# A change to a kernel

A Trainium2 kernel in Tile for eight cores. Each change is traced through the code before it is run; then its result is given, and at the end why.

## The inputs

From the reference program:

~~~python
D_MODEL = 2048
BATCH = 1
SEQ = 256
DEPTH = 1
D_FF = 5632
A_HEADS = 8
A_HEAD_DIM = 128
Q_LORA = 512
KV_LORA = 256
IDX_HEADS = 16
IDX_DIM = 128
TOPK_MAX = 256
Q_BLOCK = 128
B_HEADS = 8
B_HEAD_DIM = 128
CONV_WIDTH = 4
CHUNK = 64
B_WIDTH = B_HEADS * B_HEAD_DIM
D_MIX = A_HEADS * A_HEAD_DIM + B_WIDTH
IN_SPLITS = (Q_LORA, KV_LORA, IDX_DIM, IDX_HEADS, B_WIDTH, B_WIDTH, B_WIDTH, B_WIDTH, B_HEADS, B_HEADS)
D_IN = sum(IN_SPLITS)
DEEPNORM_ALPHA = (2.0 * DEPTH) ** 0.25
DEEPNORM_BETA = (8.0 * DEPTH) ** -0.25
EPS = 1e-6
kernel_name = 'hybrid_dsa_gdn_macaron_block'
~~~

The reference program's inputs, by name, type and shape, before any split over the cores:

~~~text
x: bfloat16 [1, 256, 2048]
ffn1_w_gate: bfloat16 [1, 2048, 5632]
ffn1_w_up: bfloat16 [1, 2048, 5632]
ffn1_w_down: bfloat16 [1, 5632, 2048]
ln1_g: bfloat16 [1, 2048]
ln1_b: bfloat16 [1, 2048]
w_in: bfloat16 [1, 2048, 5024]
q_norm_g: bfloat16 [1, 512]
kv_norm_g: bfloat16 [1, 256]
w_uq: bfloat16 [1, 512, 8, 128]
w_uk: bfloat16 [1, 8, 128, 256]
w_uv: bfloat16 [1, 8, 256, 128]
w_q_idx: bfloat16 [1, 512, 2048]
k_idx_ln_g: bfloat16 [1, 128]
k_idx_ln_b: bfloat16 [1, 128]
conv_w: bfloat16 [1, 4, 3072]
a_log: bfloat16 [1, 8]
dt_bias: bfloat16 [1, 8]
o_norm_g: bfloat16 [1, 128]
w_out: bfloat16 [1, 2048, 2048]
ln2_g: bfloat16 [1, 2048]
ln2_b: bfloat16 [1, 2048]
ffn2_w_gate: bfloat16 [1, 2048, 5632]
ffn2_w_up: bfloat16 [1, 2048, 5632]
ffn2_w_down: bfloat16 [1, 5632, 2048]
ln3_g: bfloat16 [1, 2048]
ln3_b: bfloat16 [1, 2048]
~~~

## The kernel

This version passes the check below. Parts that the changes do not touch are left out, as marked.

~~~python
from concourse import mybir
import concourse.bass as bass
A8 = ("core_a", "core_b", "hbm")
BF = mybir.dt.bfloat16
F32 = mybir.dt.float32
I32 = mybir.dt.int32
ALU = mybir.AluOpType
ACTF = mybir.ActivationFunctionType
AX = mybir.AxisListType
GROUPS = [list(range(8))]
ALPHA = 2.0 ** 0.25
EPS = 1e-6
# ... lines 13 to 26 left out
def kernel(tc, ins, outs):
    nc = tc.nc
    V, S, P, T, Q = nc.vector, nc.scalar, nc.gpsimd, nc.tensor, nc.sync
    with (
        tc.sbuf_pool(name="wp", bufs=1) as wp,
        tc.sbuf_pool(name="cp", bufs=1) as cp,
        tc.sbuf_pool(name="ar", bufs=1) as ar,
        tc.sbuf_pool(name="r1", bufs=1) as r1,
        tc.sbuf_pool(name="rot", bufs=2) as rot,
        tc.psum_pool(name="ps", bufs=1) as pp,
    ):
        def psA(shape, dt=F32, name="psa"):
            return pp.tile(shape, dt, name=name, tag="A", bufs=3)
        def psG(shape, dt=F32, name="psg"):
            return pp.tile(shape, dt, name=name, tag="G", bufs=3)
        def psB(shape, dt=F32, name="psb"):
            return pp.tile(shape, dt, name=name, tag="B", bufs=2)
        class Arena:
            def __init__(self):
                self.at = 0
                self.off = {}
            def tile(self, shape, dt, name, at=None, tag=None):
                n = 1
                for v in shape[1:]:
                    n *= v
                n = (n * (2 if dt == BF else 4) + 31) // 32 * 32
                if at is None:
                    o = self.at
                    self.at += n
                else:
                    o = at if isinstance(at, int) else self.off[at]
                self.off[name] = o
                return ar.tile(shape, dt, name=name, tag=name, offset=o)
        ap = Arena()
        hhs = [ap.tile([128, 6, 2, 256], BF, "hh1"), None]
        zzs = [ap.tile([128, 4, 2, 128], F32, "zz1"), None, None]
        hT = ap.tile([128, 8, 16, 32], BF, "hT")
        h1 = ap.tile([128, 16, 32], F32, "h1")
        h2 = ap.tile([128, 16, 32], F32, "h2")
        kva = ap.tile([128, 8, 3, 32], F32, name="kva")
        oaa = ap.tile([128, 8, 256], BF, name="oaa")
        oba = ap.tile([128, 8, 256], BF, name="oba")
        md = ap.tile([128, 8, 64], F32, name="md")
        STAGE = ap.at
        class Comm:
            def __init__(self, *outs):
                self.cm = tc.collective(replica_groups=GROUPS, shared_outs=list(outs), sems=len(outs))
                self.cc = self.cm.__enter__()
                self.sems = list(self.cc.sems)
            def _go(self, dst, src, **kw):
                r = self.sems.pop(0)
                inc = self.cc.remote_dma_broadcast_einops(dst, src, remote_sem=r, **kw)
                self.cc.wait_inc(r, inc, acquire=[dst])
                if not self.sems:
                    self.cm.__exit__(None, None, None)
            def a2a(self, dst, src):
                self._go(dst, src, rearrange="R p S f -> S p R f")
            def allgather(self, dst, src):
                self._go(dst, src, repeat="R p f -> S p R f")
# ... lines 86 to 88 left out
        def load(depth=2, after=None, **kw):
            d = Q.dma_start(**kw)
            if after is not None:
                tc.add_manual_dep(d.ins, after.ins.name, SYNC, reason="load gate")
            if depth and len(inflight) >= depth:
                tc.add_manual_dep(d.ins, inflight[-depth].ins.name, SYNC, reason="load depth")
            inflight.append(d)
            return d
        wz = cp.tile([128, 512], BF, name="wz")
        P.memset(wz[:], 0.0)
        def warm(n, ps_new=None):
            pz_ = (ps_new or psG)([128, 512], name="wps")
            for _ in range(n):
                tc.keep_in_program_order(T.matmul(pz_[:], wz[:, 0:128], wz[:], start=True, stop=True))
        pid_q = Q.partition_id()
        pid_v = V.partition_id()
        xtok = ap.tile([128, 2, 2048], BF, name="xtok")
        xv = ins["x"][0].rearrange("(i p) d -> p i d", p=128)
        S.preload_act_table_set("silu_and_others")
        for c in range(8):
            S.dma_start(out=xtok[:, :, c * 256:(c + 1) * 256], in_=xv[:, :, c * 256:(c + 1) * 256])
        def ffn_weights(pref, dup, depth):
            wx = r1.tile([128, 16, 768], BF, name=pref + "wx", tag=pref + "wx", offset=0)
            wy = [r1.tile([128, 4, 640], BF, name=f"{pref}wy{c}", tag=f"{pref}wy{c}", offset=24576 + 5120 * c) for c in range(4)]
            wd = r1.tile([128, 6, 2048], BF, name=pref + "wd", tag=pref + "wd", offset=45568)
            sg, su = [ins[pref + n][0].rearrange("(k p) f -> p k f", p=128) for n in ("_w_gate", "_w_up")]
            def ld_x(kc, part, k0=0, k1=4):
                ks = slice(kc * 4 + k0, kc * 4 + k1)
                if part:
                    load(depth, out=wx[:, ks, 448:768], in_=su[:, ks, 384:704])
                else:
                    load(depth, out=wx[:, ks, 0:448], in_=sg[:, ks, 0:448])
            def ld_y(kc, part, k0=0, k1=4):
                ks = slice(kc * 4 + k0, kc * 4 + k1)
                if part:
                    load(depth, out=wy[kc][:, k0:k1, 0:256], in_=sg[:, ks, 448:704])
                else:
                    load(depth, out=wy[kc][:, k0:k1, 256:640], in_=su[:, ks, 0:384])
            dsrc = ins[pref + "_w_down"][0]
            def ld_d(c, gate=None):
                cs = slice(c * 512, (c + 1) * 512)
                load(depth, gate, out=wd[:, 0:3, cs], in_=dsrc[0:384, cs].rearrange("(k p) f -> p k f", p=128))
                load(depth, gate, out=wd[:, 3:5, cs], in_=dsrc[448:704, cs].rearrange("(k p) f -> p k f", p=128))
                load(depth, gate, out=wd[0:64, 5, cs], in_=dsrc[384:448, cs])
                if dup:
                    load(depth, gate, out=wd[64:128, 5, cs], in_=dsrc[384:448, cs])
            q4 = range(4)
            if dup:
# ... lines 137 to 139 left out
                for part in range(2):
                    for kc in range(1 - part, 4):
                        ld_x(kc, part)
                        ld_y(kc, part)
                for c in q4:
                    ld_d(c)
            else:
                for kc in q4:
                    ld_x(kc, 0)
                    ld_x(kc, 1)
                for kc in q4:
                    ld_y(kc, 0)
                    ld_y(kc, 1)
                return wx, wy, wd, lambda gate: [ld_d(c, gate) for c in q4]
            return wx, wy, wd
# ... lines 155 to 158 left out
        P.iota(dxi[:], pattern=[[1, 128]], base=0, channel_multiplier=-1)
        dx = ap.tile([128, 128], F32, name="dx")
        V.tensor_copy(dx[:], dxi[:])
        idf = cp.tile([128, 128], F32, name="idf")
        V.tensor_scalar(idf[:], dx[:], 0.0, None, ALU.is_equal)
        idb = cp.tile([128, 128], BF, name="idb")
        V.tensor_copy(idb[:], idf[:])
# ... lines 166 to 168 left out
        for kp in range(8):
            pt = psB([128, 2, 256], BF, name="xtp")
            for kk in range(2):
                k = kp * 2 + kk
                for i in range(2):
                    T.transpose(pt[:, kk, i * 128:(i + 1) * 128], xtok[:, i, k * 128:(k + 1) * 128], idb[:])
# ... lines 175 to 190 left out
        S.dma_start(out=alog[:], in_=ins["a_log"][:, :].to_broadcast([128, 1]))
        dtb = cp.tile([128, 1], BF, name="dtb")
        S.dma_start(out=dtb[:], in_=ins["dt_bias"][:, :].to_broadcast([128, 1]))
# ... lines 194 to 274 left out
        def vcol(nm):
            r, n = vrow[nm]
            return vT[:, r:r + n]
# ... lines 278 to 281 left out
        def ffn(w, rhs, hl, emit, ks=tuple(range(16))):
            wx, wy, wd = w
# ... lines 284 to 318 left out
            for c in range(4):
                for b in range(2):
                    ps = psB([128, 2, 256], name="dn")
                    for kk in range(2):
                        dt = c * 4 + b * 2 + kk
                        ds = slice(dt * 128, (dt + 1) * 128)
# ... lines 325 to 352 left out
        def ln_finish(zz, pst, g, b, epst, dests, wide=False):
# ... lines 354 to 359 left out
            var = rot.tile([128, 32], F32, name="var")
            V.tensor_tensor(var[:], mu, mu, ALU.mult)
            V.tensor_tensor(var[:], st[:, 1, :], var[:], ALU.subtract)
            rs = rot.tile([128, 32], F32, name="rs")
            S.activation(rs[:], var[:], ACTF.Ln, bias=epst[:])
            S.activation(rs[:], rs[:], ACTF.Exp, scale=-0.5)
            u = rot.tile([128, 4, 4, 32], F32, name="zg", bufs=1)
            zc = zz[:, :, 0, :].rearrange("p c (q t) -> p c q t", q=4)
            def vec_(v, q0, q1, c0, c1):
                return v.rearrange("p (c q) -> p c q", q=4)[:, c0:c1, q0:q1].unsqueeze(3).to_broadcast([128, c1 - c0, q1 - q0, 32])
            def tok(v, q0, q1, c0, c1):
                return v.unsqueeze(1).unsqueeze(1).to_broadcast([128, c1 - c0, q1 - q0, 32])
            order = tc.manual_schedule(engines={mybir.EngineType.DVE, mybir.EngineType.Pool})
            order.__enter__()
            for q0, q1, out, then in dests:
                for eng, c0, c1 in ((P, 0, 1), (V, 1, 4)):
                    a = (q0, q1, c0, c1)
                    uu = u[:, c0:c1, q0:q1, :]
                    eng.tensor_tensor(uu, zc[:, c0:c1, q0:q1, :], tok(mu, *a), ALU.subtract)
                    eng.tensor_tensor(uu, uu, vec_(g, *a), ALU.mult)
                    eng.tensor_tensor(uu, uu, tok(rs[:], *a), ALU.mult)
                    eng.tensor_tensor(out[:, c0:c1], uu, vec_(b, *a), ALU.add)
# ... lines 382 to 384 left out
        def ln_full(h, u, b):
            return V.tensor_tensor(h, u[:].rearrange("p c q t -> p (c q) t"), b.unsqueeze(2).to_broadcast([128, 16, 32]), ALU.add)
        zz1 = zzs[0]
        def chunk_bufs(dt, srcs, dsts, pre):
            ss, dd = [], []
            for i, (c, q0, q1) in enumerate(CHUNKS):
                ss.append(ap.tile([128, 8, q1 - q0, 32], dt, f"{pre}s{i}", at=srcs[i]))
                dd.append(ap.tile([128, 8, (q1 - q0) * 32], dt, f"{pre}d{i}", at=dsts[i]))
            return ss, dd
        def emitter(cm, ss, dd, zz, res, pst, stats):
            def emit(c, b, ps):
                i = c if c < 3 else 3 + b
                src, dst = ss[i], dd[i]
                q0, q1 = CHUNKS[i][1:]
                o = b * 2 - q0
                S.copy(src[:, :, o:o + 2, :].rearrange("p s k t -> p k s t"), ps[:].rearrange("p k (s t) -> p k s t", s=8))
                if b * 2 + 2 < q1:
                    return
                cm.a2a(dst[:], src[:].rearrange("p s k t -> p s (k t)"))
                red = rot.tile([128, 128], F32, name="red")
                n = (q1 - q0) * 32
                V.tensor_reduce(red[:, 0:n], dst[:].rearrange("p r f -> p f r"), AX.X, ALU.add)
                V.scalar_tensor_tensor(zz[:, c, 0, q0 * 32:q1 * 32], res[:, c * 4 + q0:c * 4 + q1, :].rearrange("p k t -> p (k t)"), 2.0 * ALPHA,
                                       red[:, 0:n], ALU.mult, ALU.add)
                stats(zz, i, pst)
            return emit
        t0, t1, t2 = ap.off["xtok"], ap.off["trl"], ap.off["xT"]
        rss, rsd = chunk_bufs(F32, (t2, t2 + 4096, t2, t2 + 4096, t2 + 6144), (t1, t1 + 4096, t0, t0 + 4096, t0 + 6144), "rs")
        cm1 = Comm(*[t[:] for t in rsd], hT[:].rearrange("p r k t -> p r (k t)"))
        pst1 = psA([128, 2, 128], name="pst1")
        emit1 = emitter(cm1, rss, rsd, zz1, xo, pst1, ln_chunk)
        ffn(f1, lambda k: xT[:, k, :], True, emit1)
        win = ins["w_in"][0]
        wab = wp.tile([128, 16, 16], BF, name="wab")
        load(in_=win[:, 5008:5024].rearrange("(k p) f -> p k f", p=128), out=wab[:])
        wuk = wp.tile([128, 8, 256], BF, name="wuk")
        load(out=wuk[:], in_=ins["w_uk"][0].rearrange("h d r -> d h r"))
        wlat = r1.tile([128, 16, 912], BF, name="wlat", offset=0)
        for kc in range(8):
            load(out=wlat[:, kc * 2:(kc + 1) * 2, :],
                 in_=win[kc * 256:(kc + 1) * 256, 0:912].rearrange("(k p) f -> p k f", p=128))
        wgdn = [r1.tile([128, 16, 128], BF, name=f"wgdn{i}", offset=29184 + 4096 * i) for i in range(4)]
        SLOT = (2, 0, 1, 3)
        def load_gdn(i, **kw):
            for kc in range(2):
                load(out=wgdn[SLOT[i]][:, kc * 8:(kc + 1) * 8],
                     in_=win[kc * 1024:(kc + 1) * 1024, bass.ds(pid_q * 128 + (912 + 1024 * i), 128)].rearrange("(k p) f -> p k f", p=128), **kw)
        load_gdn(1)
        load_gdn(2)
        ap.at = STAGE
        h1hl = ap.tile([128, 2, 16, 32], BF, name="h1hl")
        u1 = ln_finish(zz1, pst1, vcol("ln1_g"), vcol("ln1_b"), epsc4,
                       [(0, 4, h1hl[:, 0].rearrange("p (c q) t -> p c q t", q=4),
                         lambda: cm1.allgather(hT[:].rearrange("p r k t -> p r (k t)"), h1hl[:, 0].rearrange("p k t -> p (k t)")))], wide=True)
        cm2 = Comm(kva[:].rearrange("p r j t -> p r (j t)"), oaa[:], oba[:], md[:])
        for eng, k0, k1 in ((P, 0, 5), (V, 5, 16)):
            kk = slice(k0, k1)
            eng.tensor_tensor(h1[:, kk], u1[:].rearrange("p c q t -> p (c q) t")[:, kk], vcol("ln1_b")[:, kk].unsqueeze(2).to_broadcast([128, k1 - k0, 32]), ALU.add)
            gate = eng.tensor_tensor(h1hl[:, 1, kk], h1[:, kk], h1hl[:, 0, kk], ALU.subtract)
        wqi = r1.tile([128, 4, 2048], BF, name="wqi", offset=45568)
        for k in range(4):
            load(out=wqi[:, k, :], in_=ins["w_q_idx"][0][k * 128:(k + 1) * 128, :], after=gate)
        wuq = r1.tile([128, 4, 1024], BF, name="wuq", offset=45568 + 16384)
        for k in range(2):
            load(out=wuq[:, k * 2:k * 2 + 2, :], in_=ins["w_uq"][0][k * 256:(k + 1) * 256].rearrange("(k p) h d -> p k (h d)", p=128), after=gate)
        load_gdn(0)
        load_gdn(3)
        wuv = wp.tile([128, 8, 2, 128], BF, name="wuv")
        for kc in range(2):
            load(out=wuv[:, kc * 4:(kc + 1) * 4], in_=ins["w_uv"][0][kc * 4:(kc + 1) * 4].rearrange("h (j p) d -> p h j d", p=128))
        wout = wp.tile([128, 16, 256], BF, name="wout")
        for kc in range(2):
            load(out=wout[:, kc * 8:(kc + 1) * 8], in_=ins["w_out"][0][kc * 1024:(kc + 1) * 1024].rearrange("(k p) f -> p k f", p=128))
        pe_order = tc.manual_schedule(engines={mybir.EngineType.PE})
        pe_order.__enter__()
        pl = psA([128, 8, 64], name="pl")
        for j in range(8):
            m = 128 if j < 7 else 16
            for k in range(16):
                T.matmul(pl[0:m, j, :], wlat[:, k, j * 128:j * 128 + m], h1hl[:, :, k, :], start=(k == 0), stop=(k == 15))
        lhi = rot.tile([128, 8, 32], F32, name="lhi", tag="tmp2k", bufs=2)
        lat = ap.tile([128, 8, 32], F32, name="lat")
        S.copy(lhi[:, 0:7, :], pl[:, 0:7, 32:64])
        V.tensor_tensor(lat[:, 0:7, :], pl[:, 0:7, 0:32], lhi[:, 0:7, :], ALU.add)
        S.copy(lhi[0:16, 7, :], pl[0:16, 7, 32:64])
        V.tensor_tensor(lat[0:16, 7, :], pl[0:16, 7, 0:32], lhi[0:16, 7, :], ALU.add)
        sq = ap.tile([128, 8, 32], F32, name="sq")
        S.activation(sq[:, 0:7, :], lat[:, 0:7, :], ACTF.Square)
        V.tensor_copy(sq[:, 7, :], lat[:, 6, :])
        wsel = ap.tile([128, 16, 2], BF, name="wsel")
# ... lines 475 to 485 stand in the diff
            S.activation(e, e, ACTF.Exp, scale=-1.0)
        xpad = ap.tile([128, 3, 260], BF, name="xpad")
        P.memset(xpad[:, :, 0:3], 0.0)
        ee = ap.tile([128, 4, 256], F32, name="ee", at="hh1")
        qk = ap.tile([128, 2, 256], F32, name="qk", at=ap.off["hh1"] + 4096)
        sqk = ap.tile([128, 2, 256], BF, name="sqk")
        rn = ap.tile([128, 2, 256], F32, name="rn", at="zz1")
        qkn = ap.tile([128, 2, 256], BF, name="qkn")
        vv = ap.tile([128, 256], BF, name="vv")
        qn, kn = qkn[:, 0, :], qkn[:, 1, :]
        def project(i):
            pg = psG([128, 256], name="pg")
# ... lines 498 to 504 stand in the diff
                T.matmul(pg[:], wgdn[SLOT[i]][:, k, :], hT[:, :, k, :], start=(k == 0), stop=(k == 15))
                if k in PARTS[i]:
                    yield pg
        def conv_in(s, pg):
            S.copy(xpad[:, s, 3:259], pg[:])
        def conv(s):
            pc = psB([128, 256], name="pc")
            for w in range(4):
                T.matmul(pc[:], diag[:, s * 4 + w, :], xpad[:, s, w:w + 256], start=(w == 0), stop=(w == 3))
            sigm(ee[:, s, :], pc[:])
            o = qk[:, s, :] if s < 2 else vv[:]
            V.tensor_tensor(o, ee[:, s, :], pc[:], ALU.mult)
        def l2n(s):
            S.activation(sqk[:, s, :], qk[:, s, :], ACTF.Square)
            pq_ = psG([128, 256], name="pss")
            T.matmul(pq_[:], ones_b[:], sqk[:, s, :], start=True, stop=True)
            S.activation(rn[:, s, :], pq_[:], ACTF.Ln, bias=epsc[:])
            S.activation(rn[:, s, :], rn[:, s, :], ACTF.Exp, scale=-0.5)
            V.scalar_tensor_tensor(qkn[:, s, :], qk[:, s, :], 128.0 ** -0.5 if s == 0 else 1.0, rn[:, s, :], ALU.mult, ALU.mult)
        pls = psA([128, 8, 32], name="pls")
# ... lines 525 to 530 left out
        V.scalar_tensor_tensor(lst[:, 2, :], pls[:, 6, :], 1.0 / 128, sm[:, 0, :], ALU.mult, ALU.subtract)
        V.tensor_copy(sm[:, 1, :], pls[:, 4, :])
        V.tensor_tensor(lst[:, 1, :], sm[:, 1, :], pls[:, 5, :], ALU.add)
        V.tensor_scalar(lst[:, 1, :], lst[:, 1, :], 1.0 / 256, None, ALU.mult)
        V.tensor_reduce(lst[:, 0, :], pls[:, 0:4, :].rearrange("p k t -> p t k"), AX.X, ALU.add)
        S.activation(lst[:, 1:3, :], lst[:, 1:3, :], ACTF.Ln, bias=epsc[:])
        S.activation(lst[:, 1:3, :], lst[:, 1:3, :], ACTF.Exp, scale=-0.5)
        S.activation(lst[:, 0, :], lst[:, 0, :], ACTF.Ln, bias=epsc[:], scale=1.0 / 512)
        S.activation(lst[:, 0, :], lst[:, 0, :], ACTF.Exp, scale=-0.5)
        V.tensor_tensor(sm[:, 1, :], lat[:, 6, :], lst[:, 3, :], ALU.subtract)
        V.scalar_tensor_tensor(sm[:, 1, :], sm[:, 1, :], vcol("k_idx_ln_g"), lst[:, 2, :], ALU.mult, ALU.mult)
        V.tensor_scalar(kvx[:, 2, :], sm[:, 1, :], vcol("k_idx_ln_b"), None, ALU.add)
        for j in range(2):
            V.scalar_tensor_tensor(kvx[:, j, :], lat[:, 4 + j, :], vcol("kv_norm_g")[:, j:j + 1], lst[:, 1, :], ALU.mult, ALU.mult)
        cm2.allgather(kva[:].rearrange("p r j t -> p r (j t)"), kvx[:].rearrange("p j t -> p (j t)"))
        cq = ap.tile([128, 4, 32], F32, name="cq")
        V.tensor_tensor(cq[:], lat[:, 0:4, :], vcol("q_norm_g").unsqueeze(2).to_broadcast([128, 4, 32]), ALU.mult)
        V.tensor_tensor(cq[:], cq[:], lst[:, 0, :].unsqueeze(1).to_broadcast([128, 4, 32]), ALU.mult)
        cqhl = ap.tile([128, 4, 2, 32], BF, name="cqhl")
        V.tensor_copy(cqhl[:, :, 0, :], cq[:])
        V.tensor_tensor(cqhl[:, :, 1, :], cq[:], cqhl[:, :, 0, :], ALU.subtract)
        pw = psA([32, 16], name="pw")
        T.transpose(pw[:], lat[0:16, 7, :], idf[0:16, 0:16])
# ... lines 554 to 562 stand in the diff
        V.tensor_scalar(ga[:, 1, :], pgt[:, :, 1], -80.0, None, ALU.max)
        S.activation(ga[:, 0, :], gx[:], ACTF.Abs)
        S.activation(ga[:], ga[:], ACTF.Exp, scale=-1.0)
        S.activation(ga[:], ga[:], ACTF.Ln, bias=onec)
        gg = ap.tile([128, 2], F32, name="gg")
        V.scalar_tensor_tensor(gg[:], gx[:], 0.0, ga[:, 0, :], ALU.max, ALU.add)
        V.tensor_scalar(gg[:], gg[:], nexpa[:], None, ALU.mult)
        bt = ap.tile([128, 2], F32, name="bt")
        S.activation(bt[:], ga[:, 1, :], ACTF.Exp, scale=-1.0)
        gB = ap.tile([128, 2, 2, 128], F32, name="gB")
        V.tensor_copy(gB[:, 0], gg[:].unsqueeze(2).to_broadcast([128, 2, 128]))
        V.tensor_copy(gB[:, 1], ga[:, 1, :].unsqueeze(2).to_broadcast([128, 2, 128]))
        conv(1)
        pw2 = psA([128, 16], name="pw2")
        T.matmul(pw2[:], rep[0:32, :], wtk[:], start=True, stop=True)
        wcol = ap.tile([128, 4], F32, name="wcol")
        for hh_ in range(4):
            V.tensor_copy(wcol[hh_ * 32:hh_ * 32 + 32, :], pw2[hh_ * 32:hh_ * 32 + 32, :].rearrange("p (g h) -> p g h", h=4)[:, :, hh_])
# ... lines 581 to 583 left out
        qi = ap.tile([128, 16, 32], F32, name="qi", at=ap.off["zz1"] + 2048)
        tmpq = rot.tile([128, 16, 32], F32, name="tmpq", tag="tmp2k", bufs=2)
        def q_half(half):
            pq = psA([128, 8, 64], name="pq")
            for hh_ in range(8):
                h = half * 8 + hh_
                for k in range(4):
                    T.matmul(pq[:, hh_, :], wqi[:, k, h * 128:(h + 1) * 128], cqhl[:, k, :, :], start=(k == 0), stop=(k == 3))
            hs = slice(half * 8, half * 8 + 8)
            S.copy(tmpq[:, hs, :], pq[:, :, 32:64])
            V.tensor_tensor(qi[:, hs, :], pq[:, :, 0:32], tmpq[:, hs, :], ALU.add)
# ... lines 595 to 597 left out
        pgc = psG([128, 2, 2], name="pgc")
# ... lines 599 to 602 left out
        ksc = ap.tile([128, 2, 2], F32, name="ksc")
        gcb = ap.tile([128, 2, 2], F32, name="gcb")
        V.tensor_tensor(gcb[:, 0, :], gc[:, 0, :], ga[:, 1, :], ALU.subtract)
        V.tensor_tensor(gcb[:, 1, :], gc[:, 1, :], gc[:, 0, :], ALU.subtract)
        S.activation(ksc[:], gcb[:], ACTF.Exp)
        pgr = psG([128, 2, 128], name="pgr")
        pgr2 = psG([128, 2, 128], name="pgr2")
# ... lines 610 to 615 left out
        S.activation(eg[:], pgr[:], ACTF.Exp)
        uT = ap.tile([128, 3, 2, 128], F32, name="uT")
        for i in range(2):
            V.scalar_tensor_tensor(uT[:, 1, i, :], pgr2[:, i, :], gc[:, 0, i:i + 1], mT[:], ALU.subtract, ALU.add)
            V.scalar_tensor_tensor(uT[:, 2, i, :], pgr[:, i, :], gcb[:, 0, i:i + 1], mL[:], ALU.subtract, ALU.add)
# ... lines 621 to 628 left out
        def idx(g):
            if g % 2 == 0:
                pis.append(psA([128, 2, 256], name="pi"))
            T.matmul(pis[-1][:, g % 2, :], qi[:, g * 4:(g + 1) * 4, :], kva[:, :, 2, :], start=True, stop=True)
            if g % 2 == 1:
                S.activation(rl[:, g - 1:g + 1, :], pis[-1][:], ACTF.Relu)
        sc = ap.tile([128, 256], F32, name="sc")
        att = ap.tile([128, 2, 256], F32, name="att")
        def score(g):
            T.matmul(psc[:], selw[:, g, :], rl[:, g, :], start=(g == 0), stop=(g == 3))
            if g == 3:
                V.tensor_tensor(sc[:], psc[:], cm[:], ALU.add)
        def logit(g):
            pa = psA([128, 256], name="pa")
            for r in range(2):
                T.matmul(pa[:], ql[:, r, g * 4:(g + 1) * 4, :], kva[:, :, r, :], start=(r == 0), stop=(r == 1))
            V.scalar_tensor_tensor(att[:, g, :], pa[:], 128.0 ** -0.5, biasA[:, g, :], ALU.mult, ALU.add)
        psc = psA([128, 256], name="psc")
        for g in range(4):
            idx(g)
        pKK = psG([128, 2, 128], name="pKK")
        for i in range(2):
            cs = slice(i * 128, (i + 1) * 128)
            T.matmul(pKK[:, i, :], kn[:, cs], kn[:, cs], start=True, stop=True)
# ... lines 653 to 656 left out
        ATl = ap.tile([128, 6, 2, 128], BF, name="ATl", at="uT")
        for b in range(6):
            (V if b == 0 else P).tensor_tensor(ATl[:, b], AT[:], lev[:, b, :].unsqueeze(1).to_broadcast([128, 2, 128]), ALU.mult)
        XX = ap.tile([128, 2, 2, 128], BF, name="XX")
        idb2 = idb[:].unsqueeze(1).to_broadcast([128, 2, 128])
        V.tensor_tensor(XX[:, 0], idb2, xt0[:], ALU.subtract)
        V.tensor_tensor(XX[:, 1], idb2, ATl[:, 0], ALU.subtract)
        def level_y(b, XX):
            pY = psG([128, 2, 128], name="pY")
            for i in range(2):
                T.matmul(pY[:, i, :], ATl[:, b, i, :], XX[:, 0, i, :], start=True, stop=True)
            Y = rot.tile([128, 2, 128], BF, name="Y")
            S.activation(Y[:], pY[:], ACTF.Copy, scale=-1.0)
            pZ = psG([128, 2, 2, 128], name="pZ")
            T.matmul(pZ[:], idb[:], XX[:], start=True, stop=False, skip_group_check=True)
            return Y, pZ
        def level_z(b, XX, YZ):
            Y, pZ = YZ
            if b < 5:
                for i in range(2):
                    T.matmul(pZ[:, 0, i, :], XX[:, 1, i, :], Y[:, i, :], start=False, stop=False, skip_group_check=True)
            for i in range(2):
                T.matmul(pZ[:, 1, i, :], Y[:, i, :], XX[:, 1, i, :], start=False, stop=(i == 1), skip_group_check=True)
            Xn = rot.tile([128, 2, 2, 128], BF, name="Xn")
            if b < 5:
                S.copy(Xn[:, 0], pZ[:, 0])
                (V.tensor_copy if b < 3 else S.copy)(Xn[:, 1], pZ[:, 1])
# ... lines 684 to 781 stand in the diff
        def state(n):
            i, rr = chunk_rows(n)
            pS = psG([128, 128], name="pS")
            T.matmul(pS[:], kd[rr, i, :], vn[rr, i, :], start=True, stop=True)
            if n == 0:
                V.tensor_copy(Sb[1][:], pS[:])
                return
            cd = eg[:, i, rr.stop - 1:rr.stop]
            V.scalar_tensor_tensor(Sb[n + 1][:], Sb[n][:], cd, pS[:], ALU.mult, ALU.add)
        def newv(n):
            i, rr = chunk_rows(n)
# ... lines 793 to 819 stand in the diff
            T.matmul(pai[:, i, :], kn[:, cs], qn[:, cs], start=True, stop=True)
        ai = ap.tile([128, 2, 128], BF, name="ai")
        V.tensor_tensor(ai[:], pai[:], DT[:, 0], ALU.mult)
        qd = ap.tile([128, 256], BF, name="qd")
        P.tensor_tensor(qd[:], qn, eg[:].rearrange("p i c -> p (i c)"), ALU.mult)
        po = psA([128, 2, 256], name="po")
        for j in range(2):
            for st_ in range(2):
                T.matmul(po[:, j, :], kvt[:, st_, j * 128:(j + 1) * 128], pTs[:, st_, :], start=(st_ == 0), stop=(st_ == 1))
        ol = ap.tile([128, 2, 256], BF, name="ol", at="qf")
        V.tensor_copy(ol[:, 0, :], po[:, 0, :])
        S.copy(ol[:, 1, :], po[:, 1, :])
        poT = psB([128, 256], name="poT")
        for i in range(2):
            cs = slice(i * 128, (i + 1) * 128)
            T.matmul(poT[:, cs], vn[:, i, :], ai[:, i, :], start=True, stop=False, skip_group_check=True)
            for n in range(2 * i, 2 * i + 2):
                cs = slice(n * 64, (n + 1) * 64)
                if n:
                    T.matmul(poT[:, cs], Sb[n][:], qd[:, cs], start=False, stop=(n % 2 == 1), skip_group_check=True)
        pov = psA([128, 8, 32], name="pov")
# ... lines 841 to 846 left out
        so = ap.tile([128, 256], BF, name="so")
        S.activation(so[:], poT[:], ACTF.Square)
        pso = psG([128, 256], name="pso")
        T.matmul(pso[:], ones_o[:], so[:], start=True, stop=True)
        ro = ap.tile([128, 256], F32, name="ro")
        S.activation(ro[:], pso[:], ACTF.Ln, bias=epsc[:])
        S.activation(ro[:], ro[:], ACTF.Exp, scale=-0.5)
        V.tensor_tensor(sz[:], poT[:], sz[:], ALU.mult)
        ob = ap.tile([128, 256], BF, name="ob")
        V.tensor_tensor(ob[:], sz[:], ro[:], ALU.mult)
# ... lines 857 to 859 left out
        cm2.allgather(oaa[:], oa[:])
        cm2.allgather(oba[:], ob[:])
        hT2 = ap.tile([128, 2, 8, 8, 32], BF, name="hT2", at="hT")
        at_s = [STAGE + 8192 + o for o in (0, 2048, 4096, 6144, 7168)]
        rst, rsu = chunk_bufs(BF, at_s, [o + 8192 for o in at_s], "rt")
        oall = ap.tile([128, 2, 8, 256], BF, name="oall", at=STAGE + 24576)
        pm = [psB([128, 256], name=f"pm{j}") for j in range(2)]
        oav = oaa[:].rearrange("p r (h t) -> p r h t", h=8)
# ... lines 868 to 870 left out
        for j in range(2):
            for k in range(8):
                T.matmul(pm[j][:], wout[:, 8 + k, j * 128:(j + 1) * 128], oba[:, k, :], start=False, stop=(k == 7))
        ms = ap.tile([128, 8, 2, 32], F32, name="ms", at=STAGE + 2048)
        for j in range(2):
            (S.copy, V.tensor_copy)[j](ms[:, :, j, :], pm[j][:].rearrange("p (s t) -> p s t", s=8))
# ... lines 877 to 882 left out
        for h in range(2):
            hs = slice(h * 256, h * 256 + 256)
# ... lines 885 to 920 left out
~~~

## The check

Each version is built for the chip and then run in the instruction-level simulator with its race detector on. The run must end, and the outputs must be finite and agree with the reference within bounds. A version can fail by a data race, a semaphore race, a deadlock, NaN or inf, wrong values, a read of memory that it has not written, or a refusal by the build. The simulator fills memory that was never written with NaN and refuses most reads of bytes that still belong to an earlier tile. Tile gives a tile its slot at its first write; tiles of one tag take their slots in the order in which the code first writes them, while other ready work may be reordered; a deadlock over slots is found when the kernel is built.

## Change 1, to the kernel above

~~~diff
--- before.py
+++ after.py
@@ -475,11 +475,10 @@
         for i in range(2):
             w = V.tensor_copy(wsel[:, :, i:i + 1], wab[:, :, bass.ds(pid_v + 8 * i, 1)])
             tc.add_manual_dep(w.ins, gate.ins.name, NOSYNC, reason="after ln1")
-        pab = psG([2, 256], name="pab")
-        for k in range(16):
-            T.matmul(pab[:], wsel[:, k, :], hT[:, :, k, :], start=(k == 0), stop=(k == 15))
-        abs_ = ap.tile([2, 256], F32, name="abs_")
-        S.copy(abs_[:], pab[:])
+        pgt = psG([128, 2, 2], name="pgt")
+        for i in range(2):
+            for k in range(16):
+                T.matmul(pgt[:, i, :], hT[:, i * 4:(i + 1) * 4, k, :], wsel[:, k, :], start=(k == 0), stop=(k == 15))
         def sigm(e, x):
             S.activation(e, x, ACTF.Exp, scale=-1.0)
             S.activation(e, e, ACTF.Ln, bias=onec)
@@ -498,7 +497,7 @@
             for k in range(16):
                 T.matmul(pg[:], wgdn[SLOT[i]][:, k, :], hT[:, :, k, :], start=(k == 0), stop=(k == 15))
             return pg
-        PARTS = ((3, 7, 11, 15), (), (7, 15), (3, 7, 11, 15))
+        PARTS = ((3, 7, 11, 15), (), (3, 7, 11, 15), (3, 7, 11, 15))
         def project_parts(i):
             pg = psB([128, 256], name="pgp")
             for k in range(16):
@@ -554,9 +553,6 @@
         wtk = ap.tile([32, 16], F32, name="wtk")
         V.tensor_copy(wtk[:], pw[:])
         conv_in(1, project(1))
-        pgt = psG([128, 2, 2], name="pgt")
-        for i in range(2):
-            T.matmul(pgt[:, i, :], abs_[:, i * 128:(i + 1) * 128], idf[0:2, 0:2], start=True, stop=True)
         gx = ap.tile([128, 2], F32, name="gx")
         V.tensor_scalar(gx[:], pgt[:, :, 0], dtf[:], None, ALU.add)
         ga = ap.tile([128, 2, 2], F32, name="ga")
@@ -684,98 +680,90 @@
             else:
                 V.tensor_copy(Xn[:, 1], pZ[:, 1])
             return Xn
-        g2 = project_parts(2)
+        qf = ap.tile([128, 8, 32], F32, name="qf")
+        tq2 = rot.tile([128, 8, 32], F32, name="tq2", tag="tmp2k", bufs=2)
+        qhl = ap.tile([128, 8, 2, 32], BF, name="qhl")
+        def uq_half(half):
+            pq = psA([128, 4, 64], name="pq")
+            for hh_ in range(4):
+                h = half * 4 + hh_
+                for k in range(4):
+                    T.matmul(pq[:, hh_, :], wuq[:, k, h * 128:(h + 1) * 128], cqhl[:, k, :, :], start=(k == 0), stop=(k == 3))
+            hs = slice(half * 4, half * 4 + 4)
+            S.copy(tq2[:, hs], pq[:, :, 32:64])
+            V.tensor_tensor(qf[:, hs], pq[:, :, 0:32], tq2[:, hs], ALU.add)
+            V.tensor_copy(qhl[:, hs, 0, :], qf[:, hs])
+            V.tensor_tensor(qhl[:, hs, 1, :], qf[:, hs], qhl[:, hs, 0, :], ALU.subtract)
+        ql = ap.tile([128, 2, 8, 32], F32, name="ql")
+        tql = rot.tile([128, 2, 8, 32], F32, name="tql", tag="tmp2k", bufs=2)
+        def uk_half(r):
+            pq = psA([128, 8, 64], name="pq")
+            for h in range(8):
+                T.matmul(pq[:, h, :], wuk[:, h, r * 128:(r + 1) * 128], qhl[:, h, :, :], start=True, stop=True)
+            S.copy(tql[:, r], pq[:, :, 32:64])
+            V.tensor_tensor(ql[:, r], pq[:, :, 0:32], tql[:, r], ALU.add)
+        kbe = ap.tile([128, 2, 128], BF, name="kbe")
+        kd = ap.tile([128, 2, 128], BF, name="kd")
+        vb = ap.tile([128, 2, 128], BF, name="vb")
+        def tok(src):
+            ptk = psG([128, 2, 128], BF, name="ptk")
+            for i in range(2):
+                T.transpose(ptk[:, i, :], src[:, i * 128:(i + 1) * 128], idb[:])
+            return ptk
+        g2, g0, g3 = project_parts(2), project_parts(0), project_parts(3)
         next(g2)
+        uq_half(0)
+        uq_half(1)
         score(0)
+        yz = level_y(1, XX)
         score(1)
-        yz = level_y(1, XX)
+        XX = level_z(1, XX, yz)
         score(2)
-        XX = level_z(1, XX, yz)
+        ptk = tok(kn)
+        for i in range(2):
+            S.activation(kbe[:, i, :], ptk[:, i, :], ACTF.Copy, scale=ksc[:, 0, i:i + 1])
+            S.activation(kd[:, i, :], ptk[:, i, :], ACTF.Copy, scale=ksc[:, 1, i:i + 1])
+        yz = level_y(2, XX)
         score(3)
-        yz = level_y(2, XX)
-        conv_in(2, next(g2))
         XX = level_z(2, XX, yz)
-        yz = level_y(3, XX)
         m8 = ap.tile([128, 8], F32, name="m8")
         for r in range(8):
             V.max(m8[:], sc[:])
             V.match_replace(sc[:], m8[:], sc[:], MARK)
         V.tensor_scalar(sc[:], sc[:], -2.0e38, NEG, ALU.is_gt, ALU.mult)
-        pq = psA([128, 8, 64], name="pq")
-        for h in range(8):
-            for k in range(4):
-                T.matmul(pq[:, h, :], wuq[:, k, h * 128:(h + 1) * 128], cqhl[:, k, :, :], start=(k == 0), stop=(k == 3))
-        qf = ap.tile([128, 8, 32], F32, name="qf")
-        tq2 = rot.tile([128, 8, 32], F32, name="tq2", tag="tmp2k", bufs=2)
-        S.copy(tq2[:], pq[:, :, 32:64])
-        V.tensor_tensor(qf[:], pq[:, :, 0:32], tq2[:], ALU.add)
-        qhl = ap.tile([128, 8, 2, 32], BF, name="qhl")
-        V.tensor_copy(qhl[:, :, 0, :], qf[:])
-        V.tensor_tensor(qhl[:, :, 1, :], qf[:], qhl[:, :, 0, :], ALU.subtract)
+        uk_half(0)
+        uk_half(1)
+        yz = level_y(3, XX)
+        next(g2)
+        XX = level_z(3, XX, yz)
+        next(g2)
+        conv_in(2, next(g2))
+        yz = level_y(4, XX)
+        logit(0)
+        XX = level_z(4, XX, yz)
+        logit(1)
         conv(2)
-        XX = level_z(3, XX, yz)
-        yz = level_y(4, XX)
-        g0 = project_parts(0)
+        yz = level_y(5, XX)
         next(g0)
-        XX = level_z(4, XX, yz)
-        ptk = psG([128, 2, 2, 128], BF, name="ptk")
-        for i in range(2):
-            T.transpose(ptk[:, 0, i, :], kn[:, i * 128:(i + 1) * 128], idb[:])
-            T.transpose(ptk[:, 1, i, :], vv[:, i * 128:(i + 1) * 128], idb[:])
-        kbe = ap.tile([128, 2, 128], BF, name="kbe")
-        kd = ap.tile([128, 2, 128], BF, name="kd")
-        vb = ap.tile([128, 2, 128], BF, name="vb")
-        for i in range(2):
-            S.activation(kbe[:, i, :], ptk[:, 0, i, :], ACTF.Copy, scale=ksc[:, 0, i:i + 1])
-            S.activation(kd[:, i, :], ptk[:, 0, i, :], ACTF.Copy, scale=ksc[:, 1, i:i + 1])
-            S.activation(vb[:, i, :], ptk[:, 1, i, :], ACTF.Copy, scale=bt[:, i:i + 1])
-        ql = ap.tile([128, 2, 8, 32], F32, name="ql")
-        tql = rot.tile([128, 2, 8, 32], F32, name="tql", tag="tmp2k", bufs=2)
-        for r in range(2):
-            pq = psA([128, 8, 64], name="pq")
-            for h in range(8):
-                T.matmul(pq[:, h, :], wuk[:, h, r * 128:(r + 1) * 128], qhl[:, h, :, :], start=True, stop=True)
-            S.copy(tql[:, r], pq[:, :, 32:64])
-            V.tensor_tensor(ql[:, r], pq[:, :, 0:32], tql[:, r], ALU.add)
+        XX = level_z(5, XX, yz)
         next(g0)
-        yz = level_y(5, XX)
-        logit(0)
-        XX = level_z(5, XX, yz)
-        logit(1)
-        V.tensor_tensor(att[:], att[:], sc[:].unsqueeze(1).to_broadcast([128, 2, 256]), ALU.add)
-        nmx = ap.tile([128, 2], F32, name="nmx")
-        V.tensor_reduce(nmx[:], att[:], AX.X, ALU.max, negate=True)
-        pe = ap.tile([128, 2, 256], F32, name="pe", at="qi")
-        ssum = ap.tile([128, 2], F32, name="ssum")
-        for g in range(2):
-            S.activation(pe[:, g, :], att[:, g, :], ACTF.Exp, bias=nmx[:, g:g + 1], accum_out=ssum[:, g:g + 1])
-        V.reciprocal(ssum[:], ssum[:])
-        pb = ap.tile([128, 2, 256], BF, name="pb", at="sc")
-        for g in range(2):
-            V.tensor_scalar(pb[:, g, :], pe[:, g, :], ssum[:, g:g + 1], None, ALU.mult)
-        next(g0)
-        conv_in(0, next(g0))
-        pval = psG([128, 2, 128], name="pval")
+        ptk = tok(vv)
+        for i in range(2):
+            S.activation(vb[:, i, :], ptk[:, i, :], ACTF.Copy, scale=bt[:, i:i + 1])
         pkc = psG([128, 2, 128], name="pkc")
         for i in range(2):
             T.matmul(pkc[:, i, :], kbe[:, i, :], XX[:, 1, i, :], start=True, stop=True)
-            T.matmul(pval[:, i, :], XX[:, 1, i, :], vb[:, i, :], start=True, stop=True)
         kcd = ap.tile([128, 2, 128], BF, name="kcd")
         S.copy(kcd[:], pkc[:])
+        next(g0)
+        pval = psG([128, 2, 128], name="pval")
+        for i in range(2):
+            T.matmul(pval[:, i, :], XX[:, 1, i, :], vb[:, i, :], start=True, stop=True)
         val = ap.tile([128, 2, 128], F32, name="val")
-        V.tensor_copy(val[:], pval[:])
         vn = ap.tile([128, 2, 128], BF, name="vn")
-        V.tensor_copy(vn[0:64, 0, :], pval[0:64, 0, :])
-        kvb = ap.tile([128, 2, 256], BF, name="kvb", at="h1hl")
-        for j in range(2):
-            P.tensor_copy(kvb[:, j, :].rearrange("p (r t) -> p r t", r=8), kva[:, :, j, :])
-        pk = psA([128, 2, 256], BF, name="pk")
-        for st_ in range(2):
-            for j in range(2):
-                T.transpose(pk[:, st_, j * 128:(j + 1) * 128], kvb[:, j, st_ * 128:(st_ + 1) * 128], idb[:])
-        kvt = ap.tile([128, 2, 256], BF, name="kvt")
-        S.copy(kvt[:], pk[:])
-        conv(0)
+        S.copy(vn[0:64, 0, :], pval[0:64, 0, :])
+        S.copy(val[:], pval[:])
+        conv_in(0, next(g0))
         Sb = [None] + [ap.tile([128, 128], BF, name=f"Sb{n}") for n in range(1, 4)]
         def chunk_rows(n):
             return n // 2, slice(64 * (n % 2), 64 * (n % 2) + 64)
@@ -793,27 +781,47 @@
             pv_ = psG([128, 128], name="pvn")
             T.matmul(pv_[rr, :], kcd[:, i, rr], Sb[n][:], start=True, stop=True)
             V.tensor_tensor(vn[rr, i, :], val[rr, i, :], pv_[rr, :], ALU.subtract)
+        V.tensor_tensor(att[:], att[:], sc[:].unsqueeze(1).to_broadcast([128, 2, 256]), ALU.add)
+        nmx = ap.tile([128, 2], F32, name="nmx")
+        V.tensor_reduce(nmx[:], att[:], AX.X, ALU.max, negate=True)
+        pe = ap.tile([128, 2, 256], F32, name="pe", at="qi")
+        ssum = ap.tile([128, 2], F32, name="ssum")
+        for g in range(2):
+            S.activation(pe[:, g, :], att[:, g, :], ACTF.Exp, bias=nmx[:, g:g + 1], accum_out=ssum[:, g:g + 1])
+        V.reciprocal(ssum[:], ssum[:])
+        pb = ap.tile([128, 2, 256], BF, name="pb", at="sc")
+        for g in range(2):
+            V.tensor_scalar(pb[:, g, :], pe[:, g, :], ssum[:, g:g + 1], None, ALU.mult)
         state(0)
-        g3 = project_parts(3)
-        next(g3)
+        kvb = ap.tile([128, 2, 256], BF, name="kvb", at="h1hl")
+        for j in range(2):
+            P.tensor_copy(kvb[:, j, :].rearrange("p (r t) -> p r t", r=8), kva[:, :, j, :])
+        pk = psA([128, 2, 256], BF, name="pk")
+        for st_ in range(2):
+            for j in range(2):
+                T.transpose(pk[:, st_, j * 128:(j + 1) * 128], kvb[:, j, st_ * 128:(st_ + 1) * 128], idb[:])
+        kvt = ap.tile([128, 2, 256], BF, name="kvt")
+        S.copy(kvt[:], pk[:])
+        conv(0)
         newv(1)
         next(g3)
         state(1)
         next(g3)
         newv(2)
         l2n(0)
+        next(g3)
         state(2)
+        sz = ap.tile([128, 256], F32, name="sz")
+        pz = next(g3)
+        sigm(ee[:, 3, :], pz[:])
+        V.scalar_tensor_tensor(sz[:], ee[:, 3, :], vcol("o_norm_g"), pz[:], ALU.mult, ALU.mult)
+        newv(3)
         pT = psA([128, 2, 256], BF, name="pT")
         for st_ in range(2):
             for g in range(2):
                 T.transpose(pT[:, st_, g * 128:(g + 1) * 128], pb[:, g, st_ * 128:(st_ + 1) * 128], idb[:])
         pTs = ap.tile([128, 2, 256], BF, name="pTs", at="qhl")
         V.tensor_copy(pTs[:], pT[:])
-        sz = ap.tile([128, 256], F32, name="sz")
-        pz = next(g3)
-        sigm(ee[:, 3, :], pz[:])
-        V.scalar_tensor_tensor(sz[:], ee[:, 3, :], vcol("o_norm_g"), pz[:], ALU.mult, ALU.mult)
-        newv(3)
         pai = psG([128, 2, 128], name="pai")
         for i in range(2):
             cs = slice(i * 128, (i + 1) * 128)
~~~

### Trace

1. The hunks in order.
 - Hunk 1: `pab` [2,256] on tag G and its SBUF copy `abs_` are removed. `pgt` [128,2,2] on tag G is now written here by 32 matmuls, with `hT` stationary and `wsel` moving.
 - Hunk 2: `PARTS[2]` goes from two stops to four, on tag B.
 - Hunk 3: the old `pgt` matmuls against `idf` are removed. The readers `gx` and `ga` stay.
 - Hunk 4: `uq_half`, `uk_half` and `tok` are introduced. `ptk` becomes two smaller G tiles. Levels 1 to 5, score, logit and the projections are interleaved anew. `pval` is now evacuated on ScalarE.
 - Hunk 5: the softmax, `kvb`/`pk` and `conv(0)` move into the state chain. `g3` advances at other points, and `pT` moves after `newv(3)`.

2. Hunk 1, shapes. `hT` is [128, 8, 16, 32] as (R, k, t). `hT[:, i * 4:(i + 1) * 4, k, :]` has 4 runs of 32, stepping 512 elements: 128 stationary columns. `wsel[:, k, :]` has 2 moving columns, so the output is [128, 2], which is `pgt[:, i, :]`. For i=0 the columns are tokens 0..127 (R 0..3), and for i=1 they are 128..255. The old form wrote `pab[j, tok]` and turned it over, so `pgt[tok, i, j]` was column j of `wsel` for token i*128+tok. The indices agree. Both operands are bf16 in SBUF, and partitions come from dim 0 only. The column runs are a later-dim step within the partition, inside the tile.

3. Do the two groups in one bank spoil each other? Group i=0 runs k=0..15 and stops before group i=1 starts. The Trainium skill's PSUM page says a starting matmul clears the written bits of the whole bank in its quadrants, but leaves the data. Nothing adds to columns 0..1 after i=0 has finished, so its sums stand. Closed.

4. Who holds G now? `pgt` lives from the first k=0 matmul until `V.tensor_scalar(ga[:, 1, :], pgt[:, :, 1], ...)`. In the printed lines between, only `project(1)` takes a G tile, released by `conv_in`. That makes two of three slots. The reader `gx` of `pgt` needs `dtf`, which does not come from a later G tile in the printed code. Lines 525 to 530 are not shown; `pls` there is an A tile. No cycle appears.

5. Does anything still read `abs_`? Both its printed uses go. Later arena tiles move down by 1024 bytes. The overlays named by tile (`qf`, `qhl`, `sc`, `h1hl`, `uT`) follow their names. `ms` covers STAGE+2048..4096, where `lat` and `sq` sit ahead of the removed tile and do not move. `rst`, `rsu` and `oall` lie over working tiles now shifted; their first writes wait for releases, and no producer of `oa` or `ob` waits for them. The total shrinks.

6. Counting generator stops. `g2` yields at 3, 7, 11 and 15. The calls are: before `uq_half(0)`, after `level_y(3)`, after `level_z(3)`, and `conv_in(2, next(g2))`. The fourth call has done k=15 with stop, so `conv_in` reads a complete sum. `g0`: after `level_y(5)`, after `level_z(5)`, after `kcd`, then `conv_in(0, next(g0))`. `g3`: after `newv(1)`, after `state(1)`, after `l2n(0)`, then `pz`. Each makes four.

7. Tag B, two slots. Creating three generators runs no body, so each `pgp` is made at its first `next`. The sequence is `pgp`(g2), `pc`(2), `pgp`(g0), `pc`(0), `pgp`(g3), `poT`. `pc`(2) comes after `conv_in(2)`, `pgp`(g0) after `pc`(2) is issued, and `pc`(0) after `conv_in(0)`. At most two are live, and each is released by ScalarE or VectorE work that needs no later PE instruction.

8. Tag A, three slots. `pis` holds two and is released by Relu. The two `uq_half` tiles are written next, then `psc` at `score(0)`. Could `psc` be stranded? `pq` of half 0 takes the third slot, half 1 takes the first `pi` after its Relu, and `psc` takes the next freed. `psc` then stays until `V.tensor_tensor(sc[:], psc[:], ...)` after `score(3)`, with no A tile between. `uk_half(0)`, `uk_half(1)`, two `pa`, `pk`, `pT` and `po` follow, each evacuated by operations on finished data. No circle.

9. Tag G in the levels. First trip: `pY`, `pZ` of level 1, then `ptk` for `kn` after `level_z(1)`. `level_y(2)` needs `XX` from the copies out of `pZ`, so `pZ` of level 1 is draining; `ptk` holds one slot, `pY` and `pZ` of level 2 the other two. `ptk` is released by four ScalarE activations with `ksc`, computed from `pgc` earlier. Last trip: `ptk` for `vv`, `pkc`, `pval`, `pS`; `vv` was made by `conv(2)` before the transposes, and `bt` long before. It closes the same way, without a later matmul in any release.

10. Tag `tmp2k`, two slots: `lhi`, `tmpq`, `tq2`, `tql` in first-write order. `tq2` takes the slot of `lhi`, read last at `lat`. `tql` takes `tmpq`'s, whose readers precede the idx matmuls. Is the whole of `tq2` and `tql` written before being read? Each half reads only the slice it wrote: `hs` 0..3 then 4..7, and r 0 then 1.

11. Values in the query path. `uq_half` writes `qhl` for heads 0..3 and 4..7 before `uk_half` reads all eight. `uk_half(r)` fills `ql[:, r]`, and `logit` reads both r afterwards. `logit(1)` precedes the moved `att` addition, and `sc` has passed the eight max rounds and the mask scaling by then. `pb` overlays `sc` only after that addition, and `pe` overlays `qi` after the idx matmuls.

12. State chain. `S.copy(vn[0:64, 0, :], pval[0:64, 0, :])` gives `state(0)` its rows; `val` gives `newv(1)` to `newv(3)` theirs. ScalarE may read PSUM and write bf16 SBUF. `pkc` and `pval` occupy separate tiles, so `kcd`'s copy does not share a bank with the later `pval` matmuls. `conv(0)` precedes `l2n(0)`, which precedes `pai`. `pT` reads a finished `pb`; `pTs` overlays `qhl` (1024 bytes each) after `uk_half`.

13. Names: the new `tok(src)` does not disturb `ln_finish`, which has a local `tok`. `kd` and `kbe` are written from the `kn` transposes well before `pkc` and `state`.

14. Weighing: no fault has been followed to a failure. The riskiest new access is the long-lived `pgt` with a stepped stationary operand; it closes by `hT`'s shape, the completed first group, and only one other printed G tile live with it. Unshown lines leave a small doubt over slots. The forecast is that the version passes.

Verdict before the run: it passes the check (chance of passing: 87 in 100).

### Result

The version was refused by the build.

~~~text
AssertionError: matmul: the stationary operand (lhsT) lowers to [[4096, 128], [512, 4], [1, 32]], which must be a [K, M] pattern with exactly one free dimension (got 3 dims including the partition dim); slice or rearrange lhsT so its free dims merge (the compiler back end: "RHS AP can only have one free dimension")
~~~

## Trying a fix

The build refuses the stationary operand of the new `pgt` matmul. In `hT` [128, 8, 16, 32] a row holds 4096 elements and one R step is 512, so `hT[:, i * 4:(i + 1) * 4, k, :]` lowers to [4096, 128], [512, 4], [1, 32]. The two free dims cannot merge, since the runs of 32 tokens lie 512 apart. Step 2 saw these runs but took them for 128 legal stationary columns; as the moving operand of `pab` they were legal. Hunk 1 set it off by swapping the operands. A repair can give each k its 128 tokens in one run. A copy with k outside R does so and keeps the direct `pgt` and one output per half. It can lie at `ap.at` without advancing it, over tiles first written later. The other printed stationary slices, such as those of `qi`, `ql` and `wuq`, merge.

~~~diff
--- before.py
+++ after.py
@@ -476,8 +476,11 @@
             w = V.tensor_copy(wsel[:, :, i:i + 1], wab[:, :, bass.ds(pid_v + 8 * i, 1)])
             tc.add_manual_dep(w.ins, gate.ins.name, NOSYNC, reason="after ln1")
+        hTs = ap.tile([128, 16, 8, 32], BF, name="hTs", at=ap.at)
+        for i, eng in enumerate((V, P)):
+            eng.tensor_copy(hTs[:, :, i * 4:(i + 1) * 4, :].rearrange("p k r t -> p r k t"), hT[:, i * 4:(i + 1) * 4, :, :])
         pgt = psG([128, 2, 2], name="pgt")
         for i in range(2):
             for k in range(16):
-                T.matmul(pgt[:, i, :], hT[:, i * 4:(i + 1) * 4, k, :], wsel[:, k, :], start=(k == 0), stop=(k == 15))
+                T.matmul(pgt[:, i, :], hTs[:, k, i * 4:(i + 1) * 4, :], wsel[:, k, :], start=(k == 0), stop=(k == 15))
         def sigm(e, x):
             S.activation(e, x, ACTF.Exp, scale=-1.0)
~~~

In `hTs` the R step is 32, so four R blocks merge into [1, 128]. The copies wait for the gather of `hT`. The 8192 bytes overlap tiles such as `xpad`, whose first writes come later and wait for the `pgt` matmuls, which need none of them; the arena already reaches STAGE+32768 through `oall`. The remaining risk is a fault in the new interleaving that the refusal hid, or an overlap in lines not shown. Chance of passing: 80 in 100.

The patched version passed the check.

The run confirms that the merged stationary operand builds and that the new order of hunks 4 and 5 passes with it, though no hunk was tested alone; the patched version was not run on a chip. The patch cures the fault for the check and keeps the direct `pgt`. It gives up 8192 bytes for a while and adds two copies, for which the `pgt` matmuls wait, and the first write of `xpad` waits for those matmuls.

## Why change 1 failed

The rule that decides is the build's own: outside the DoubleRow modes, a stationary operand is a [K, M] pattern whose free dimensions merge into one. Two neighbouring dimensions of more than one element each merge only where the outer step equals the inner count times the inner step. Before the change `hT[:, :, k, :]`, with the same 512-element step between its runs, was a moving operand, which the build takes with more free dimensions, and the stationary side held `wsel[:, k, :]` and a contiguous slice of `abs_`.

On a chip. The build refuses this version, so no program exists and nothing reaches a chip.

The trace in hindsight. Step 2 had the step and the run length in hand, and passed them because the partitions come from dim 0 and the runs lie inside the tile. That shows legal bytes, not a legal pattern. The printed hint was that the stationary operands in the passing lines, such as `wlat[:, k, j * 128:j * 128 + m]`, `wgdn[SLOT[i]][:, k, :]` and `qi[:, g * 4:(g + 1) * 4, :]`, all merge into one run, while the change swaps the operands' roles. Step 14 named the stepped stationary operand as the riskiest access, then closed it by `hT`'s shape.

Step 5's "Later arena tiles move down by 1024 bytes" is only partly true, because hunks 4 and 5 also change the order of the `ap.tile` calls. `qf` no longer follows the 32-byte `m8` and moves down by 1056; `kbe` now follows the 2048-byte `ql` and moves up by 992. This has no part in the refusal.

To carry over. When a change moves a tensor from the moving to the stationary side of a matmul, write out its [step, count] pairs and check that the free dimensions merge into one; here the four R blocks of 32 tokens, taken at one `k` of 16, do not.
